# A change to a kernel

A Trainium2 kernel in raw Bass. Each change is traced through the code before it is run; then its result is given, and at the end why.

## The inputs

From the reference program:

~~~python
D_MODEL = 1024
BATCH = 1
SEQ = 256
DEPTH = 2
DEC_BATCH = 8
DEC_SEQ = 1
PAST_LEN = 2048
PAGE_SIZE = 128
H_RET = 4
DK_RET = 128
DV_RET = 256
H_GDN = 4
DK_GDN = 128
DV_GDN = 256
CONV_W = 4
H_X = 4
HD_X = 256
N_MEM = 256
D_FF = 2816
CHUNK = 64
ROPE_BASE = 10000.0
EPS = 1e-6
RET_QK = H_RET * DK_RET
RET_V = H_RET * DV_RET
GDN_QK = H_GDN * DK_GDN
GDN_V = H_GDN * DV_GDN
CONV_DIM = 2 * GDN_QK + GDN_V
X_W = H_X * HD_X
_W_IN_SIZES = (RET_QK, RET_QK, RET_V, RET_V, CONV_DIM, GDN_V, H_GDN, H_GDN, X_W, 3 * D_MODEL)
W_IN_DIM = sum(_W_IN_SIZES)
W_IN_SPLITS = tuple(sum(_W_IN_SIZES[:i]) for i in range(1, len(_W_IN_SIZES)))
kernel_name = 'hybrid_retention_gdn_memory_decoder_step'
~~~

The reference program's inputs, by name, type and shape:

~~~text
x_prompt: float32 [1, 256, 1024]
x_sample: float32 [8, 1, 1024]
mem_prompt: float32 [1, 256, 1024]
state_ret: float32 [2, 8, 4, 128, 256]
state_gdn: float32 [2, 8, 4, 128, 256]
state_conv: float32 [2, 8, 3, 2048]
cache_mem_k: float32 [2, 8, 256, 4, 256]
cache_mem_v: float32 [2, 8, 256, 4, 256]
norm_ffn1_pre: float32 [2, 1024]
norm_ffn1_post: float32 [2, 1024]
ffn1_w_in: float32 [2, 1024, 5632]
ffn1_w_out: float32 [2, 2816, 1024]
norm_mix_pre: float32 [2, 1024]
norm_mix_post: float32 [2, 1024]
w_in: float32 [2, 1024, 10248]
gdn_conv_w: float32 [2, 4, 2048]
gdn_a_log: float32 [2, 4]
gdn_dt_bias: float32 [2, 4]
gdn_norm: float32 [2, 256]
norm_mem: float32 [2, 1024]
w_mem_k: float32 [2, 1024, 1024]
w_mem_v: float32 [2, 1024, 1024]
w_branch_ret: float32 [2, 1024, 1024]
w_branch_gdn: float32 [2, 1024, 1024]
w_branch_mem: float32 [2, 1024, 1024]
w_out: float32 [2, 1024, 1024]
norm_ffn2_pre: float32 [2, 1024]
norm_ffn2_post: float32 [2, 1024]
ffn2_w_in: float32 [2, 1024, 5632]
ffn2_w_out: float32 [2, 2816, 1024]
~~~

## The kernel

This version passes the check below. Parts that the changes do not touch are left out, as marked.

~~~python
from contextlib import ExitStack
import numpy as np
import concourse.bass as bass
from concourse import mybir
F32 = mybir.dt.float32
F32R = mybir.dt.float32r
ALU = mybir.AluOpType
ACT = mybir.ActivationFunctionType
AX = mybir.AxisListType
P = 128
L = 2
D = 1024
KT = D // P
SEQ, NS = 256, 8
# ... lines 15 to 17 left out
H = 4
DK, DV = 128, 256
NM = 256
# ... lines 21 to 26 left out
PHASES = [("mv", 4, 2), ("f1i", 22, 2), ("f1o", 16, 0), ("mk", 4, 2), ("mq", 4, 2),
# ... lines 28 to 33 left out
        self.name, self.groups, self.tiles, self.c0, self.m0, self.base = name, groups, tiles, c0, m0, base
        self.peel = last
def plan():
    found, c, m, uses = {}, 0, 0, [0] * 4
    for k, (name, groups, tiles) in enumerate(PHASES):
        after = PHASES[k + 1][2] if k + 1 < len(PHASES) else None
# ... lines 40 to 45 left out
        else:
            for b in range(2):
                uses[b] += groups // 4
    return found, uses
PLAN, BANK_USES = plan()
# ... lines 51 to 57 stand in the diff
                                        ("gkn",), ("gqd",))) for x in (f"rd{g}", f"rS{g}") + more]
         + ["gd0", "rn0", "rn1", "gd1", "gbr0", "gG0", "gQ0", "gd2", "gbr1", "gG1", "gQ1", "gd3", "gT0", "gT1"]
         + [x for g in range(LEVELS) for x in (f"gy{g}0", f"gy{g}1", f"gt{g}0", f"gt{g}1")
# ... lines 61 to 76 stand in the diff
              "conv_s gsq gqr gqk tail cso bcd gexp geb dm dme g_at "
              "gvb gvn0d gsg gvb1 gvn1d gqd gS_out gof g2sq glr o_gdn ").split()
def build(nc, x_prompt, x_sample, mem_prompt, state_ret, state_gdn, state_conv, cache_mem_k, cache_mem_v,
# ... lines 80 to 84 left out
    ctx = ExitStack()
    with ctx:
        def sb(name, shape, dt=F32):
            return ctx.enter_context(nc.sbuf_tensor(name, shape, dt))
        def sem(name):
            return ctx.enter_context(nc.semaphore(name))
# ... lines 91 to 98 left out
        ident, swap, tri, ones = (sb(n, [P, P]) for n in ("ident", "swap", "tri", "ones"))
# ... lines 100 to 106 left out
        acc, rt = sb("acc", [P, T]), sb("rt", [P, T])
# ... lines 108 to 115 left out
        mx, msum = sb("mx", [P, 8]), sb("msum", [P, 8])
        sall, pts = sb("sall", [P, 2, 4 * NS]), sb("pts", [P, KT, NS])
# ... lines 118 to 131 left out
        def at(name, offset, shape, dt=F32):
            with ExitStack() as own:
                if offset:
                    own.enter_context(nc.sbuf_tensor(name + "_below", [P, offset // 4], F32))
                return own.enter_context(nc.sbuf_tensor(name, shape, dt))
# ... lines 137 to 143 stand in the diff
        xnat = at("xnat", 0, [P, 3, D])
        yout = at("yout", 0, [P, 3, D])
# ... lines 146 to 149 left out
        mqt = at("mqt", 0, [P, KT, T])
        pt = at("pt", 8448, [P, H, 2, SEQ])
        mkn = at("mkn", 16896, [P, 2, D])
        prob = at("prob", 33792, [P, 8, NM])
        qst = at("qst", 58880, [32 + NS, D], F32R)
# ... lines 155 to 157 left out
        oh = at("oh", 16896, [P, KT, T], F32R)
        ol = at("ol", 25344, [P, KT, T], F32R)
        rot = at("rot", 41984, [P, KT, T])
        rvt = at("rvt", 50432, [P, KT, T])
# ... lines 162 to 191 left out
        mh = at("mh", 0, [P, KT, T], F32R)
# ... lines 193 to 199 stand in the diff
        split_done = [sem(f"split_done{s}") for s in range(2)]
        group_done = [sem(f"group_done{s}") for s in range(2)]
        first_done = sem("first_done")
        bank_free = [sem(f"bank_free{b}") for b in range(4)]
# ... lines 204 to 211 stand in the diff
        state_kd = sem("state_kd")
        state_stored, out_stored = sem("state_stored"), sem("out_stored")
        mk_stored, mv_stored, ret_stored, conv_stored = sem("mk_stored"), sem("mv_stored"), sem("ret_stored"), sem("conv_stored")
        gdn_stored = sem("gdn_stored")
        inv_t, inv_y = sem("inv_t"), sem("inv_y")
        wab_loaded, scr_loaded = sem("wab_loaded"), sem("scr_loaded")
        const_loaded = sem("const_loaded")
        tables_loaded, mem_saved, mem_loaded = sem("tables_loaded"), sem("mem_saved"), sem("mem_loaded")
        pro_mem, pro_pe, pro_dve, pro_act = sem("pro_mem"), sem("pro_pe"), sem("pro_dve"), sem("pro_act")
        hidden = sem("hidden")
        order_act, order_dve, waits_passed = sem("order_act"), sem("order_dve"), sem("waits_passed")
        M = {n: sem(n) for n in MILESTONES}
# ... lines 224 to 226 left out
        class Order:
# ... lines 228 to 236 left out
            def apart(self, ins):
                self.n += 1
                ins.then_inc(self.own, 1)
            def wait(self):
                self.e.wait_ge(self.own, self.n)
        def each_group(e, l, name, body, after=None, groups=None):
            ph = PLAN[name]
            if after or groups:
                for g in groups or range(ph.groups):
                    body(ph, g // 4, g % 4)
                    if after:
                        after(g)
                return
            whole = (ph.groups - ph.peel) // 4
            if whole > 1:
                with e.Fori(0, whole) as i:
                    for u in range(4):
                        body(ph, i, u)
            else:
                whole = 0
            for g in range(4 * whole, ph.groups):
                body(ph, g // 4, g % 4)
        def passed(e):
            e.sem_inc(waits_passed, 1)
        def norm_wait(e, l, name, n):
            e.wait_ge(M[name], l * 3 + n)
# ... lines 263 to 266 left out
            return l * HALF + ph.c0 // 2 + 2 * i + u // 2
# ... lines 268 to 281 stand in the diff
        @block.sync
        def _(sp):
# ... lines 284 to 352 left out
        def _(pool):
# ... lines 354 to 385 left out
            with pool.Fori(0, L) as l:
# ... lines 387 to 425 left out
                pool.wait_ge(M["xn3"], 2 * (l + 1))
                passed(pool)
                pool.dma_start(y[:, :, 0:NM], mem_t).then_inc(mem_loaded, 16)
                for s, n in ((mk_stored, 1), (mv_stored, 1), (ret_stored, 1), (gdn_stored, 1), (conv_stored, 2), (state_stored, 2 * NS)):
                    pool.wait_ge(s, (l + 1) * (16 * n))
                pool.wait_ge(M["ab_in"], l + 1)
                pool.wait_ge(M["merged"], KT * (l + 1))
        @block.tensor
        def _(pe):
            start_at_one(pe, aux_free + bank_free + group_done)
            pe.wait_ge(const_loaded, 16 * 20)
            for k in range(KT):
# ... lines 438 to 441 left out
                pe.transpose(proj[k % 4][:, SEQ:T], xnat[0:NS, 2, k * P:(k + 1) * P], ident[0:NS, 0:NS]).then_inc(pro_pe, 1)
# ... lines 443 to 453 left out
            for j in range(16):
                mm = pe.transpose(proj[1][:, j * 8:(j + 1) * 8], crow[:, j * P:(j + 1) * P], ident[0:8, 0:8])
            mm.then_inc(pro_pe, 1)
            pe.wait_ge(pro_dve, 15)
            for j in range(2):
                mm = pe.transpose(proj[2][:, j * 2:(j + 1) * 2], nrow[:, j * P:(j + 1) * P], ident[0:L, 0:L])
# ... lines 460 to 470 stand in the diff
                    n = use(l, ph, i, u)
                    if branch and u % 2:
                        pe.wait_ge(M[branch], l + 1)
                    pe.wait_ge(split_done[s], n + 2)
                    if ph.tiles:
                        for t in range(2):
                            bank = 2 * s + t
                            pe.wait_ge(bank_free[bank], bank_use(l, ph, i, u, bank) + 1)
# ... lines 479 to 500 left out
                    else:
                        bank = u // 2
                        o = proj[bank][:, 0:T]
                        if u % 2 == 0:
                            pe.wait_ge(bank_free[bank], bank_use(l, ph, i, u, bank) + 1)
# ... lines 506 to 512 left out
                            mm = pe.matmul(o, b_, high[:, kk, :], start=False, stop=(kk == FT - 1))
# ... lines 514 to 521 stand in the diff
                o = begin(l, name)
                if tiles[0][1].shape[0] <= 32:
                    passed(pe)
                for col, src in tiles:
                    n = src.shape[0]
                    mm = pe.transpose(o[0:src.shape[1], col // 512, col % 512:col % 512 + n], src, ident[0:n, 0:n])
                end(mm, name)
            with pe.Fori(0, L) as l:
                def ready(name):
                    pe.wait_ge(M[name], l + 1)
                def second(name, s):
                    pe.wait_ge(M[name], 2 * l + s + 1)
                def halves(name):
                    def wait(k):
                        if k % 4 == 0:
                            pe.wait_ge(M[name], 2 * l + k // 4 + 1)
                    return wait
                def hidden_tiles(n):
                    def wait(kk):
                        if kk in (0, HKT, FT - 1):
                            pe.wait_ge(hidden, (2 * l + n) * FT + {0: HKT, HKT: FT - 1, FT - 1: FT}[kk])
# ... lines 543 to 555 stand in the diff
                        if g == 0:
                            ready("mkt_all")
                        turn(l, f"mkt{g}", [(j * P, mkt[:, j, g * P:(g + 1) * P]) for j in range(KT)])
# ... lines 559 to 567 left out
                products(l, "mq", xh, xl, after=keys_and_decays, early=halves("xn2"))
                def spread(b):
                    o = begin(l, f"qb{b}")
                    for z in range(2):
# ... lines 572 to 615 stand in the diff
                    b = VALUES.get((g, t))
# ... lines 617 to 770 left out
                def decays(s):
                    mats = [(q, 2 * s + q // 2, q % 2) for q in range(4)]
                    o = begin(l, f"gbr{s}")
                    for q, h, c in mats:
                        pe.matmul(o[:, 0, q * P:(q + 1) * P], gb[:, c, h:h + 1].broadcast_to([P, P]), tri[:], start=True, stop=True)
                    for q, h, c in mats:
                        mm = pe.matmul(o[:, 1, q * P:(q + 1) * P], gb[:, c, 4 + h:5 + h].broadcast_to([P, P]), ident[:],
                                       start=True, stop=True)
                    end(mm, f"gbr{s}")
                    for step, other in (("gG", 4), ("gQ", 0)):
                        o = begin(l, f"{step}{s}")
                        for q, h, c in mats:
                            mm = pe.matmul(o[:, 0, q * P:(q + 1) * P], qkvt[:, 4 + h, c * P:(c + 1) * P],
                                           qkvt[:, other + h, c * P:(c + 1) * P], start=True, stop=True)
                        end(mm, f"{step}{s}")
# ... lines 786 to 886 left out
                products(l, "gz", xh, xl, after=outputs_after, mid=outputs_middle)
                products(l, "g1", xh, xl)
                ready("o_gdn")
                products(l, "b1", ohd, old)
# ... lines 891 to 908 stand in the diff
        SQ0 = {"f1o": 0, "out": 8, "f2o": 16}
# ... lines 910 to 924 left out
        def _(act):
# ... lines 926 to 934 left out
            def split(l, slot, n, size, up=None):
                act.wait_ge(raw_loaded[slot], 16 * (n + 1))
                if up is not None:
                    act.wait_ge(up_loaded[slot], 16 * (l * 22 + up + 1))
                act.wait_ge(group_done[slot], n + 1)
                act.copy(wh[:, slot, 0:size], raw[:, slot, 0:size]).then_inc(hi_done[slot], 1)
            def stream(l, name, tile=None, after=None, groups=None):
                def body(ph, i, u):
                    if tile:
                        order.fresh()
                        tile(ph, i, u)
                    size, up = two_on(name, ph, i, u)
                    split(l, u % 2, use(l, ph, i, u) + 1, size, up)
                each_group(act, l, name, body, after, groups)
# ... lines 949 to 970 left out
            def copied(l, out, func=ACT.Copy, done=None):
                def tile(ph, i, u):
                    for t in range(2):
                        bank = tile_wait(act, l, ph, i, u, t)
                        dst = out(4 * i + u, t)
                        order(act.activation(dst, proj[bank][:, 0:dst.shape[-1]], func))
                        act.sem_inc(bank_free[bank], 1)
                        if done:
                            act.sem_inc(M[done], 1)
                return tile
            def squares(l):
                def tile(ph, i, u):
                    if not ph.tiles and u % 2 == 0:
                        return
                    for t in range(2 if ph.tiles else 1):
                        slot = t if ph.tiles else u // 2
                        n = 4 * i + u if ph.tiles else i
                        bank = tile_wait(act, l, ph, i, u, t)
# ... lines 989 to 992 left out
            def scale_memory(layer):
                for k in range(KT):
                    order.apart(act.activation(memh[:, k, :], y[:, k, 0:NM], ACT.Copy, scale=gains[:, k, bass.ds(layer + 12, 1)]))
                order.wait()
                act.sem_inc(M["memhi"], 1)
# ... lines 998 to 1001 left out
            with act.Fori(0, L) as l:
                def ready(name):
                    act.wait_ge(M[name], l + 1)
                def second(name, s):
                    act.wait_ge(M[name], 2 * l + s + 1)
                def tell(name):
                    act.sem_inc(M[name], 1)
                def root(name, out):
                    o = take(act, l, name)
                    order(act.activation(rt[:], o[:, 0, 0:T], ACT.Sqrt, bias=epst[:], scale=1.0 / D))
                    release(act, name)
                    tell(out)
                def square_x(n):
                    norm_wait(act, l, "x_half", n)
                    order(act.activation(sqw[:, 0:4, :], x[:, 0:4, :], ACT.Square))
# ... lines 1017 to 1023 stand in the diff
                        order(act.copy(xh[:, c, :], y[:, c, :]))
                        tell(out)
                order.fresh()
                values = copied(l, lambda g, t: mvn[:, t, g * 256:(g + 1) * 256])
# ... lines 1028 to 1034 stand in the diff
                tell("mvn")
# ... lines 1036 to 1065 stand in the diff
                        order(act.activation(abt[:, 2], abt[:, 2], ACT.Ln, bias=ones[:, 0:1]))
                        order(act.activation(gb[:, :, 4:8], gb[:, :, 4:8], ACT.Sigmoid))
                        tell("ab_exp")
                stream(l, "rqk", after=attend)
                stream(l, "rv")
                def conv_input(ph, i, u):
                    for t in range(2):
                        bank = tile_wait(act, l, ph, i, u, t)
# ... lines 1074 to 1076 left out
                        act.sem_inc(bank_free[bank], 1)
# ... lines 1078 to 1170 left out
                stream(l, "gz", copied(l, lambda g, t: gzs[:, 2 * g + t, :], ACT.Silu), after=prompt_roots)
                tell("gates_in")
                stream(l, "g1", copied(l, lambda g, t: g1s[:, 2 * g + t, :], ACT.Sigmoid))
                tell("gates_in")
# ... lines 1175 to 1190 stand in the diff
            tt, ts_, stt = dve.tensor_tensor, dve.tensor_scalar, dve.scalar_tensor_tensor
# ... lines 1192 to 1223 left out
            dve.sem_inc(M["x_half"], 1)
            dve.sem_inc(M["x1"], 1)
# ... lines 1226 to 1241 stand in the diff
                order(tt(low, src, high.bitcast(F32), ALU.subtract))
            def hidden_tile(l, first):
                def tile(ph, i, u):
                    j = 4 * i + u
                    bank = tile_wait(dve, l, ph, i, u, 1)
                    dve.wait_ge(gate_ready, l * ACT_TILES + GATE0[ph.name] + j + 1)
                    order(tt(tmpf[:], proj[bank][:, 0:T], gate[:, u % 2, :], ALU.mult))
                    dve.sem_inc(bank_free[bank], 1)
# ... lines 1250 to 1253 left out
            def result_tile(l, gain, done):
                def tile(ph, i, u):
                    if not ph.tiles and u % 2 == 0:
                        return
                    for t in range(2 if ph.tiles else 1):
                        j = 2 * (4 * i + u) + t if ph.tiles else 2 * i + u // 2
                        slot = t if ph.tiles else u // 2
                        bank = tile_wait(dve, l, ph, i, u, t)
                        dve.wait_ge(sq_ready, l * 24 + SQ0[ph.name] + j + 1)
                        order(ts_(y[:, j, :], proj[bank][:, 0:T], gl[:, j, gain:gain + 1], None, ALU.mult))
                        order(tt(acc[:], acc[:], sqt[:, slot, :], ALU.add))
                        dve.sem_inc(bank_free[bank], 1)
                        dve.sem_inc(sq_used[slot], 1)
                        if isinstance(i, int) and j == KT - 1:
                            dve.sem_inc(M[done], 1)
                return tile
            def copy_tile(l, out):
                def tile(ph, i, u):
                    for t in range(2):
                        bank = tile_wait(dve, l, ph, i, u, t)
                        dst = out(4 * i + u, t)
                        order(cp(dst, proj[bank][:, 0:dst.shape[-1]]))
                        dve.sem_inc(bank_free[bank], 1)
                return tile
            def merge_tile(l, first, mid=None):
                def tile(ph, i, u):
                    if u % 2 == 0:
                        return
                    for t in range(2):
# ... lines 1283 to 1286 left out
                        dve.sem_inc(bank_free[bank], 1)
# ... lines 1288 to 1293 left out
            def split_memory(n):
                dve.wait_ge(M["memhi"], n)
                for k in range(KT):
                    order.apart(stt(meml[:, k, :], y[:, k, 0:NM], gmem[:, k, :], memh[:, k, :].bitcast(F32), ALU.mult, ALU.subtract))
                order.wait()
                dve.sem_inc(M["mem_split"], 1)
# ... lines 1300 to 1304 left out
            dve.wait_ge(M["stz"], 2)
            with dve.Fori(0, L) as l:
                def ready(name):
                    dve.wait_ge(M[name], l + 1)
                def second(name, s):
                    dve.wait_ge(M[name], 2 * l + s + 1)
                def tell(name):
                    dve.sem_inc(M[name], 1)
                def flat(name):
                    return take(dve, l, name)[:].rearrange("p a b -> p (a b)")
# ... lines 1315 to 1324 left out
                def per_head(row):
                    return row.rearrange("p (h b) -> p h b", b=NS).unsqueeze(2).broadcast_to([P, H, 2, NS])
# ... lines 1327 to 1338 stand in the diff
                        if k == 3:
                            order.wait()
                            tell("y_half")
                    order.wait()
# ... lines 1343 to 1345 left out
                    for c, name in ((slice(0, 4), "xh_half"), (slice(4, 8), "xh_all")):
                        norm_wait(dve, l, name, n)
# ... lines 1348 to 1354 stand in the diff
                        order(tt(x[:, c, :], x[:, c, :], y[:, c, :], ALU.add))
# ... lines 1356 to 1365 left out
                norm_x(1, 0, lambda: stream(l, "mv", groups=(2,)))
# ... lines 1367 to 1373 stand in the diff
                stream(l, "mk", groups=(1,))
                norm_x(2, 2, lambda: stream(l, "mk", groups=(2,)))
                stream(l, "mk", groups=(3,))
                def keys_and_decays(g):
# ... lines 1378 to 1382 left out
                    elif g == 2:
# ... lines 1384 to 1386 left out
                        release(dve, "gab")
                        tell("ab_in")
                        order(tt(abt[:, 0], gb[:, :, 0:4], dtb[:, l, :].unsqueeze(1).broadcast_to([P, 3, H]), ALU.add))
                        order(ts_(abt[:, 1], abt[:, 0], -1.0, None, ALU.mult))
                        order(tt(abt[:, 1], abt[:, 0], abt[:, 1], ALU.min))
                        tell("ab_neg")
                stream(l, "mq", copy_tile(l, lambda g, t: mqt[:, 2 * g + t, :]), after=keys_and_decays)
                tell("mqt")
                def score(b):
                    o = flat(f"qb{b}")
                    for m in range(2):
                        slot = unit_wait(dve, l, 2 * b + m)
                        for h in range(H):
                            order.apart(dve.tensor_tensor_reduce(junk[:, h, :], sring[:, slot, h * DV:(h + 1) * DV], o[:, h * DV:(h + 1) * DV],
                                                           1.0, 0.0, ALU.mult, ALU.add, sall[:, m, 4 * b + h:4 * b + h + 1]))
# ... lines 1402 to 1454 stand in the diff
                        dve.wait_ge(conv_ready, l * 16 + j + 1)
                        r = qkvt[:, j, 0:SEQ]
                        order(ts_(r, full[:, t, 0:SEQ], cwl[:, j, 0:1], None, ALU.mult))
# ... lines 1458 to 1557 left out
                def prepare_delta(g):
# ... lines 1559 to 1604 left out
                    elif g == 7:
# ... lines 1606 to 1610 left out
                        order.wait()
                        tell("rof")
                stream(l, "x2", merge_tile(l, True), after=prepare_delta)
# ... lines 1614 to 1623 left out
                def decays(s):
# ... lines 1625 to 1642 left out
                def gated(tiles):
                    for j in tiles:
                        dve.wait_ge(M["rgs"], l * KT + j + 1)
                        order(tt(tmpf[:], rgs[:, j, :], rout[:, j, :], ALU.mult))
# ... lines 1647 to 1670 stand in the diff
                    gam, beta = per_head(egb[:, 0:H * NS]), per_head(egb[:, H * NS:])
                    q_old, k_old = (gds[:, k].rearrange(four, d=2) for k in range(2))
                    order.apart(tt(q_old, q_old, gam, ALU.mult))
# ... lines 1674 to 1747 left out
                def second_chunk(g):
# ... lines 1749 to 1753 left out
                    elif g == 1:
# ... lines 1755 to 1760 left out
                        order.wait()
# ... lines 1762 to 1765 left out
                def finish_prompt(g):
                    if g == 0:
# ... lines 1768 to 1770 left out
                        dve.wait_ge(M["gates_in"], 2 * l + 1)
# ... lines 1772 to 1783 left out
                dve.wait_ge(M["gates_in"], 2 * l + 2)
                passed(dve)
                def merge_delta(ph, i, u):
                    for t in range(2):
                        j = 2 * (4 * i + u) + t
                        bank = tile_wait(dve, l, ph, i, u, t)
                        order(tt(tmpf[:], proj[bank][:, 0:T], g1s[:, j, :], ALU.mult))
                        dve.sem_inc(bank_free[bank], 1)
                        order(tt(y[:, j, :], y[:, j, :], tmpf[:], ALU.add))
                        parts(mh[:, j, :], ml[:, j, :], y[:, j, :])
# ... lines 1794 to 1800 stand in the diff
                order(cp(gmem[:], gains[:, :, bass.ds((l + 1) % L + 12, 1)]))
# ... lines 1802 to 1808 stand in the diff
                passed(dve)
# ... lines 1810 to 1816 stand in the diff
    ident = np.eye(P, dtype=np.float32)
    swap = ident[(i + 64) % P]
# ... lines 1819 to 1830 left out
    scale = DK ** -0.5
# ... lines 1832 to 1862 left out
~~~

## The check

Each version is built for the chip and then run in the instruction-level simulator with its race detector on. The run must end, and the outputs must be finite and agree with the reference within bounds. A version can fail by a data race, a semaphore race, a deadlock, NaN or inf, wrong values, a read of memory that it has not written, or a refusal by the build. The simulator fills memory that was never written with NaN and refuses most reads of bytes that still belong to an earlier tile. The race detector takes semaphore waits and drains, with what follows from them, as order. Queue order serves between TensorE's matmuls and transposes, except in the row-tile case below; on another engine it does not order a compute instruction's write after an earlier compute instruction's read, whatever the distance. It also counts as data races, when nothing orders them, two engines on one PSUM bank and 32-partition quadrant, reads included; two matmuls from different row tiles of one tiling mode into one bank and quadrant; and two Pool instructions in which different Q7 cores both read or both write the same 16 partitions, the cores being counted from each operand's start partition. A wait on an engine's compute instruction covers its earlier compute instructions. Most reads of SBUF or PSUM bytes last written under another tensor's name are refused, padding included.

## Change 1, to the kernel above

~~~diff
--- before.py
+++ after.py
@@ -51,7 +51,7 @@
 LEVELS = 6
 VALUES = {(2, 1): 0, (3, 0): 1, (4, 0): 2, (4, 1): 3, (5, 1): 4, (6, 0): 5, (7, 0): 6, (7, 1): 7}
 STEPS = (["n1", "p1", "n2", "mkt0", "mkt1", "gab"]
-         + ["ms0", "ms1", "mqs", "qb0", "mpt0", "mpt1", "qb1", "mo0", "mo1", "qb2", "qb3", "qb4", "qb5", "qb6", "qb7"]
+         + ["mqs", "ms0", "qb0", "ms1", "mpt0", "qb1", "qb2", "mpt1", "qb3", "mo0", "qb4", "mo1", "qb5", "qb6", "qb7"]
          + ["smt", "rw0", "rw1", "spt", "rw2", "rw3", "sv0", "rkn", "rvn0", "sv1", "rvn1", "rs0", "sv2", "sv3", "rs1", "rks",
             "sv4", "ro0", "ro1", "sv5", "rst", "rvs", "gcs", "sv6", "sv7", "rqd"]
          + [x for g, more in enumerate((("gcol", "gev"), ("gct0", "gct1"), ("gn0", "gn1"), ("gn2", "gn3"), ("gvn0",), ("gvn1",),
@@ -61,16 +61,23 @@
             + {0: ("gkS",), 1: ("gus",), 3: ("gx1", "gmt")}.get(g, (f"gx{g - 2}",))]
          + ["gv0", "gx4", "gS0", "go0", "gks", "gx5", "gv1", "gx6", "go1", "gS1", "gx7", "gm0", "gm1"]
          + ["p2", "n3", "p3"])
-PAIR, AUX_USES = {}, [0, 0]
-pair = 1
+ONE_BANK = ("n1 n2 n3 p1 p2 p3 gab smt spt rks gcs rqd gcol gev gqd gkS gmt "
+            + " ".join(f"{n}{k}" for n in ("sv", "rd", "gd") for k in range(NS)) + " "
+            + " ".join(f"{n}{s}" for n in ("gG", "gQ", "gT") + tuple(f"gy{g}" for g in range(LEVELS)) for s in range(2))).split()
+PLACE, AUX_USES, AUX_FULL = {}, [0] * 4, [0] * 4
+bank = 0
 for step in STEPS:
-    pair = 1 - pair
-    PAIR[step] = pair, AUX_USES[pair]
-    AUX_USES[pair] += 1
+    wide = 1 if step in ONE_BANK else 2
+    bank = 0 if bank + wide > 4 else bank
+    PLACE[step] = bank, wide, AUX_USES[bank:bank + wide], AUX_FULL[bank]
+    AUX_FULL[bank] += 1
+    for b in range(bank, bank + wide):
+        AUX_USES[b] += 1
+    bank = (bank + wide) % 4
 K_UNIT, V_UNIT, R_UNIT, D_UNIT, E_UNIT, NUNIT = 0, 2 * NS, 4 * NS, 5 * NS, 6 * NS, 7 * NS
 SRING = 4
 ROWS = 72
-MILESTONES = ("mem_split x1 sq1 ssq1 rt1 xn1 sqp1 rtp1 x2 sq2 ssq2 rt2 xn2 sqp2 rtp2 x3 sq3 ssq3 rt3 xn3 sqp3 rtp3 "
+MILESTONES = ("sq ssq rt sqp rtp mem_split x1 xn1 x2 xn2 x3 xn3 "
               "mvn mkt_all mkn1 ab_in ab_neg ab_exp gb_done mqt mmx mpe mpr mpT mqs sall smx stz rprod gprod gu gkst rgs "
               "spe spr sptd glr_prompt gates_in gsqt conv_p "
               "x_half sq_half y_half y_all xh_half xh_all memhi o_mem merged rraw rot rvt rkd rvn rvsd rp rS_out rof rsq rlr o_ret "
@@ -137,7 +144,7 @@
         hh = at("hh", 0, [P, FT, T], F32R)
         hl = at("hl", FT * T * 4, [P, FT, T], F32R)
         meml = at("meml", 2 * FT * T * 4, [P, KT, NM], F32R)
-        memh = at("memh", 54656, [P, KT, NM], F32R)
+        memh = at("memh", 54784, [P, KT, NM], F32R)
         mvn = at("mvn", 62976, [P, 2, D])
         mkt = at("mkt", 25088, [P, KT, NM])
         sqw = at("sqw", 29184, [P, KT, T])
@@ -193,7 +200,7 @@
         ml = at("ml", KT * T * 4, [P, KT, T], F32R)
         sb("zone", [P, ZONE // 4])
         proj = [ctx.enter_context(nc.psum_tensor(f"proj{b}", [P, 512], F32)) for b in range(4)]
-        aux = [ctx.enter_context(nc.psum_tensor(f"aux{b}", [P, 2, 512], F32)) for b in range(2)]
+        aux = ctx.enter_context(nc.psum_tensor("aux", [P, 4, 512], F32))
         raw_loaded = [sem(f"raw_loaded{s}") for s in range(2)]
         up_loaded = [sem(f"up_loaded{s}") for s in range(2)]
         hi_done = [sem(f"hi_done{s}") for s in range(2)]
@@ -204,8 +211,8 @@
         gate_ready, gate_used = sem("gate_ready"), [sem(f"gate_used{s}") for s in range(2)]
         sq_ready, sq_used = sem("sq_ready"), [sem(f"sq_used{s}") for s in range(2)]
         conv_ready, conv_used = sem("conv_ready"), [sem(f"conv_used{s}") for s in range(2)]
-        aux_full = [sem(f"aux_full{b}") for b in range(2)]
-        aux_free = [sem(f"aux_free{b}") for b in range(2)]
+        aux_full = [sem(f"aux_full{b}") for b in range(4)]
+        aux_free = [sem(f"aux_free{b}") for b in range(4)]
         unit_loaded = [sem(f"unit_loaded{s}") for s in range(SRING)]
         unit_used = [sem(f"unit_used{s}") for s in range(SRING)]
         state_new = sem("state_new")
@@ -268,14 +275,14 @@
         def bank_use(l, ph, i, u, b):
             k = 2 * i + u // 2 if ph.tiles else i
             return l * NBANK[b] + ph.base[b] + k
-        def step_of(name):
-            return PAIR[name]
         def take(e, l, name):
-            b, k = step_of(name)
-            e.wait_ge(aux_full[b], l * AUX_USES[b] + k + 1)
-            return aux[b]
+            b, wide, _, k = PLACE[name]
+            e.wait_ge(aux_full[b], l * AUX_FULL[b] + k + 1)
+            return aux[:, b:b + wide, :]
         def release(e, name):
-            e.sem_inc(aux_free[step_of(name)[0]], 1)
+            b, wide, _, _ = PLACE[name]
+            for n in range(b, b + wide):
+                e.sem_inc(aux_free[n], 1)
         def unit_wait(e, l, n):
             e.wait_ge(unit_loaded[n % SRING], 16 * (l * (NUNIT // SRING) + n // SRING + 1))
             return n % SRING
@@ -460,11 +467,12 @@
             mm.then_inc(pro_pe, 1)
             pe.wait_ge(pro_dve, 19)
             def begin(l, name):
-                b, k = step_of(name)
-                pe.wait_ge(aux_free[b], l * AUX_USES[b] + k + 1)
-                return aux[b]
+                b, wide, uses, _ = PLACE[name]
+                for n in range(wide):
+                    pe.wait_ge(aux_free[b + n], l * AUX_USES[b + n] + uses[n] + 1)
+                return aux[:, b:b + wide, :]
             def end(mm, name):
-                mm.then_inc(aux_full[step_of(name)[0]], 1)
+                mm.then_inc(aux_full[PLACE[name][0]], 1)
             def products(l, name, high, low, kind="", after=None, branch=None, groups=None, mid=None, inner=None, early=None):
                 def group(ph, i, u):
                     s = u % 2
@@ -514,8 +522,8 @@
                         mm.then_inc(group_done[s], 1)
                 passed(pe)
                 each_group(pe, l, name, group, after, groups or (range(PLAN[name].groups) if mid or inner else None))
-            def total(l, name, ready):
-                pe.wait_ge(M[ready], l + 1)
+            def total(l, name, summed):
+                norm_wait(pe, l, summed, int(name[1]))
                 o = begin(l, name)
                 end(pe.matmul(o[:, 0, 0:T], ones[:], acc[:], start=True, stop=True), name)
             def turn(l, name, tiles):
@@ -543,13 +551,13 @@
                     return wait
                 ready("mem_split")
                 products(l, "mv", memh, meml, "natural", groups=(0, 1, 2))
-                total(l, "n1", "ssq1")
+                total(l, "n1", "ssq")
                 products(l, "mv", memh, meml, "natural", groups=(3,))
                 products(l, "f1i", xh, xl, early=halves("xn1"))
                 products(l, "f1o", hh, hl, early=hidden_tiles(0))
-                total(l, "p1", "sqp1")
+                total(l, "p1", "sqp")
                 products(l, "mk", memh, meml, groups=(0, 1, 2))
-                total(l, "n2", "ssq2")
+                total(l, "n2", "ssq")
                 products(l, "mk", memh, meml, groups=(3,))
                 def keys_and_decays(g):
                     if g < 2:
@@ -572,44 +580,50 @@
                         mm = pe.matmul(o[:, z, :], selr[0:32 + NS, b:b + 1].broadcast_to([32 + NS, P]), qst[:, z * 512:(z + 1) * 512],
                                        start=True, stop=True)
                     end(mm, f"qb{b}")
+                def memory_scores(s):
+                    o = begin(l, f"ms{s}")
+                    for hd in range(2):
+                        for t in range(2):
+                            for d in range(2):
+                                j = 2 * (2 * s + hd) + d
+                                mm = pe.matmul(o[:, hd, t * 256:(t + 1) * 256], mqt[:, j, t * P:(t + 1) * P], mkt[:, j, :],
+                                               start=(d == 0), stop=(d == 1))
+                    end(mm, f"ms{s}")
+                def memory_turn(s):
+                    second("mpr", s)
+                    turn(l, f"mpt{s}", [(hd * 512 + m * 256 + t * P, prob[:, 4 * s + 2 * hd + t, m * P:(m + 1) * P])
+                                        for hd in range(2) for m in range(2) for t in range(2)])
+                def memory_values(s):
+                    second("mpT", s)
+                    o = begin(l, f"mo{s}")
+                    for hd in range(2):
+                        h = 2 * s + hd
+                        for dt in range(2):
+                            for m in range(2):
+                                mm = pe.matmul(o[:, hd, dt * 256:(dt + 1) * 256], mvn[:, m, h * 256 + dt * P:h * 256 + (dt + 1) * P],
+                                               pt[:, h, m, :], start=(m == 0), stop=(m == 1))
+                    end(mm, f"mo{s}")
                 def attend(g):
                     if g == 0:
                         ready("mqt")
-                        for s in range(2):
-                            o = begin(l, f"ms{s}")
-                            for hd in range(2):
-                                for t in range(2):
-                                    for d in range(2):
-                                        j = 2 * (2 * s + hd) + d
-                                        mm = pe.matmul(o[:, hd, t * 256:(t + 1) * 256], mqt[:, j, t * P:(t + 1) * P], mkt[:, j, :],
-                                                       start=(d == 0), stop=(d == 1))
-                            end(mm, f"ms{s}")
                         turn(l, "mqs", [(j * P, mqt[:, j, SEQ:T]) for j in range(KT)])
+                        memory_scores(0)
                     elif g == 1:
                         ready("mqs")
                         spread(0)
+                        memory_scores(1)
                     elif g == 2:
-                        for s in range(2):
-                            second("mpr", s)
-                            turn(l, f"mpt{s}", [(hd * 512 + m * 256 + t * P, prob[:, 4 * s + 2 * hd + t, m * P:(m + 1) * P])
-                                                for hd in range(2) for m in range(2) for t in range(2)])
+                        memory_turn(0)
                         spread(1)
                     else:
-                        for s in range(2):
-                            second("mpT", s)
-                            o = begin(l, f"mo{s}")
-                            for hd in range(2):
-                                h = 2 * s + hd
-                                for dt in range(2):
-                                    for m in range(2):
-                                        mm = pe.matmul(o[:, hd, dt * 256:(dt + 1) * 256], mvn[:, m, h * 256 + dt * P:h * 256 + (dt + 1) * P],
-                                                       pt[:, h, m, :], start=(m == 0), stop=(m == 1))
-                            end(mm, f"mo{s}")
                         spread(2)
+                        memory_turn(1)
                 products(l, "rqk", xh, xl, after=attend)
                 def spread_rest(g):
                     spread(3 + g)
-                    if g == 3:
+                    if g < 2:
+                        memory_values(g)
+                    elif g == 3:
                         spread(7)
                 products(l, "rv", xh, xl, after=spread_rest)
                 def values(g, t, k):
@@ -891,18 +905,18 @@
                 def merged_tiles(k):
                     pe.wait_ge(M["merged"], l * KT + k + 1)
                 products(l, "out", mh, ml, early=merged_tiles)
-                total(l, "p2", "sqp2")
-                total(l, "n3", "ssq3")
+                total(l, "p2", "sqp")
+                total(l, "n3", "ssq")
                 products(l, "f2i", xh, xl, early=halves("xn3"))
                 products(l, "f2o", hh, hl, early=hidden_tiles(1))
-                total(l, "p3", "sqp3")
+                total(l, "p3", "sqp")
             for t in range(3):
                 n = P if t < 2 else NS
                 pe.wait_ge(M["x1"], L + 1)
                 if t == 2:
                     pe.wait_ge(pro_dve, 20)
                 for k in range(KT):
-                    mm = pe.transpose(aux[t % 2][0:n, k // 4, (k % 4) * P:(k % 4 + 1) * P], x[:, k, t * P:t * P + n], ident[:])
+                    mm = pe.transpose(aux[0:n, 2 * (t % 2) + k // 4, (k % 4) * P:(k % 4 + 1) * P], x[:, k, t * P:t * P + n], ident[:])
                 mm.then_inc(pro_pe, 1)
         ACT_TILES = 22 * 2 + 16
         GATE0 = {"f1i": 0, "x2": 22, "x0": 30, "f2i": 38}
@@ -1017,7 +1031,7 @@
                     tell("sq_half")
                     ready(f"x{n}")
                     order(act.activation(sqw[:, 4:8, :], x[:, 4:8, :], ACT.Square))
-                    tell(f"sq{n}")
+                    tell("sq")
                 def high_parts(n):
                     for c, y_in, out in ((slice(0, 4), "y_half", "xh_half"), (slice(4, 8), "y_all", "xh_all")):
                         norm_wait(act, l, y_in, n)
@@ -1028,7 +1042,7 @@
                 stream(l, "mv", values, groups=(0,))
                 square_x(1)
                 stream(l, "mv", values, groups=(1,))
-                root("n1", "rt1")
+                root("n1", "rt")
                 stream(l, "mv", values, groups=(2,))
                 high_parts(1)
                 stream(l, "mv", values, groups=(3,))
@@ -1036,30 +1050,30 @@
                 stream(l, "f1i", through(l, ACT.Silu, "first"))
                 stream(l, "f1o", squares(l))
                 order.fresh()
-                root("p1", "rtp1")
+                root("p1", "rtp")
                 keys = copied(l, lambda g, t: mkt[:, 2 * g + t, :])
                 stream(l, "mk", keys, groups=(0,))
                 square_x(2)
                 stream(l, "mk", keys, groups=(1,))
-                root("n2", "rt2")
+                root("n2", "rt")
                 stream(l, "mk", keys, groups=(2,))
                 high_parts(2)
                 stream(l, "mk", keys, groups=(3,))
                 tell("mkt_all")
                 stream(l, "mq")
                 def attend(g):
-                    if g == 0:
-                        for s in range(2):
-                            second("mmx", s)
-                            o = take(act, l, f"ms{s}")
-                            for q in range(4):
-                                order.apart(act.activation(prob[:, 4 * s + q, :], o[:, q // 2, (q % 2) * 256:(q % 2 + 1) * 256], ACT.Exp,
-                                                     bias=mx[:, 4 * s + q:4 * s + q + 1], scale=DV ** -0.5,
-                                                     accum_out=msum[:, 4 * s + q:4 * s + q + 1]))
-                            order.wait()
-                            release(act, f"ms{s}")
-                            tell("mpe")
-                    elif g == 1:
+                    if g < 2:
+                        s = g
+                        second("mmx", s)
+                        o = take(act, l, f"ms{s}")
+                        for q in range(4):
+                            order.apart(act.activation(prob[:, 4 * s + q, :], o[:, q // 2, (q % 2) * 256:(q % 2 + 1) * 256], ACT.Exp,
+                                                 bias=mx[:, 4 * s + q:4 * s + q + 1], scale=DV ** -0.5,
+                                                 accum_out=msum[:, 4 * s + q:4 * s + q + 1]))
+                        order.wait()
+                        release(act, f"ms{s}")
+                        tell("mpe")
+                    elif g == 2:
                         ready("ab_neg")
                         order(act.activation(abt[:, 2], abt[:, 1], ACT.Exp))
                         order(act.activation(abt[:, 3, 0], alog[:, l], ACT.Exp))
@@ -1175,16 +1189,16 @@
                 stream(l, "b1")
                 stream(l, "out", squares(l))
                 order.fresh()
-                root("p2", "rtp2")
+                root("p2", "rtp")
                 square_x(3)
-                root("n3", "rt3")
+                root("n3", "rt")
                 high_parts(3)
                 act.wait_ge(mem_loaded, 16 * (l + 1))
                 scale_memory((l + 1) % L)
                 stream(l, "f2i", through(l, ACT.Silu, "first"))
                 stream(l, "f2o", squares(l))
                 order.fresh()
-                root("p3", "rtp3")
+                root("p3", "rtp")
         @block.vector
         def _(dve):
             order = Order(dve, order_dve)
@@ -1226,16 +1240,16 @@
             def split(l, slot, n, size):
                 dve.wait_ge(hi_done[slot], n + 1)
                 dve.tensor_sub(wl[:, slot, 0:size], raw[:, slot, 0:size], wh[:, slot, 0:size].bitcast(F32)).then_inc(split_done[slot], 1)
-            def stream(l, name, tile=None, after=None, groups=None, first=None):
+            def stream(l, name, tile=None, after=None, groups=None):
                 def body(ph, i, u):
                     if tile:
                         order.fresh()
                         tile(ph, i, u)
-                    if first:
-                        first(4 * i + u)
+                    if after:
+                        after(4 * i + u)
                     size, _ = two_on(name, ph, i, u)
                     split(l, u % 2, use(l, ph, i, u) + 1, size)
-                each_group(dve, l, name, body, after, groups)
+                each_group(dve, l, name, body, None, groups or (range(PLAN[name].groups) if after else None))
                 order.fresh()
             def parts(high, low, src):
                 order(cp(high, src))
@@ -1327,12 +1341,12 @@
                 def sum_x(n):
                     norm_wait(dve, l, "sq_half", n)
                     order(dve.tensor_reduce(acc[:], sqw[:, 0:4, :].rearrange("p k t -> p t k"), AX.X, ALU.add))
-                    ready(f"sq{n}")
+                    norm_wait(dve, l, "sq", n)
                     order(dve.tensor_reduce(tmpf[:], sqw[:, 4:8, :].rearrange("p k t -> p t k"), AX.X, ALU.add))
                     order(tt(acc[:], acc[:], tmpf[:], ALU.add))
-                    tell(f"ssq{n}")
+                    tell("ssq")
                 def norm_x(n, gain, between=None):
-                    ready(f"rt{n}")
+                    norm_wait(dve, l, "rt", n)
                     order(dve.reciprocal(rt[:], rt[:]))
                     for k in range(KT):
                         order.apart(stt(y[:, k, :], x[:, k, :], gl[:, k, gain:gain + 1], rt[:], ALU.mult, ALU.mult))
@@ -1348,7 +1362,7 @@
                         order(tt(xl[:, c, :], y[:, c, :], xh[:, c, :].bitcast(F32), ALU.subtract))
                         tell(f"xn{n}")
                 def add_result(n, nxt):
-                    ready(f"rtp{n}")
+                    norm_wait(dve, l, "rtp", n)
                     order(dve.reciprocal(rt[:], rt[:]))
                     for c in (slice(0, 4), slice(4, 8)):
                         order(tt(y[:, c, :], y[:, c, :], rt[:].unsqueeze(1).broadcast_to([P, 4, T]), ALU.mult))
@@ -1367,7 +1381,7 @@
                 stream(l, "mv", groups=(3,))
                 stream(l, "f1i", hidden_tile(l, True))
                 order(dve.memset(acc[:], 0.0))
-                stream(l, "f1o", result_tile(l, 1, "sqp1"))
+                stream(l, "f1o", result_tile(l, 1, "sqp"))
                 add_result(1, "x2")
                 stream(l, "mk", groups=(0,))
                 sum_x(2)
@@ -1402,53 +1416,61 @@
                         order.wait()
                         dve.sem_inc(unit_used[slot], 1)
                     release(dve, f"qb{b}")
+                def largest(s):
+                    o = flat(f"ms{s}").rearrange("p (q m) -> p q m", m=NM)
+                    order(dve.tensor_reduce(mx[:, 4 * s:4 * s + 4], o, AX.X, ALU.max))
+                    order(ts_(mx[:, 4 * s:4 * s + 4], mx[:, 4 * s:4 * s + 4], -DV ** -0.5, None, ALU.mult))
+                    tell("mmx")
+                def normalised(s):
+                    second("mpe", s)
+                    order(dve.reciprocal(msum[:, 4 * s:4 * s + 4], msum[:, 4 * s:4 * s + 4]))
+                    order(tt(prob[:, 4 * s:4 * s + 4, :], prob[:, 4 * s:4 * s + 4, :],
+                             msum[:, 4 * s:4 * s + 4].unsqueeze(2).broadcast_to([P, 4, NM]), ALU.mult))
+                    tell("mpr")
+                def turned(s):
+                    order(cp(pt[:, 2 * s:2 * s + 2].rearrange("p h m t -> p (h m t)"), flat(f"mpt{s}")))
+                    release(dve, f"mpt{s}")
+                    tell("mpT")
+                def attended(s):
+                    o = flat(f"mo{s}").rearrange("p (j t) -> p j t", j=4)
+                    parts(oh[:, 4 * s:4 * s + 4, 0:SEQ], ol[:, 4 * s:4 * s + 4, 0:SEQ], o)
+                    release(dve, f"mo{s}")
                 def attend(g):
                     if g == 0:
-                        for s in range(2):
-                            o = flat(f"ms{s}").rearrange("p (q m) -> p q m", m=NM)
-                            order(dve.tensor_reduce(mx[:, 4 * s:4 * s + 4], o, AX.X, ALU.max))
-                            order(ts_(mx[:, 4 * s:4 * s + 4], mx[:, 4 * s:4 * s + 4], -DV ** -0.5, None, ALU.mult))
-                            tell("mmx")
-                        order(dve.memset(qst[:].bitcast(F32), 0.0))
                         o = flat("mqs")[0:NS, :]
                         order(cp(qst[0:NS], o))
                         order(tt(qst[32:32 + NS], o, qst[0:NS].bitcast(F32), ALU.subtract))
                         release(dve, "mqs")
                         tell("mqs")
+                        largest(0)
                     elif g == 1:
-                        for s in range(2):
-                            second("mpe", s)
-                            order(dve.reciprocal(msum[:, 4 * s:4 * s + 4], msum[:, 4 * s:4 * s + 4]))
-                            order(tt(prob[:, 4 * s:4 * s + 4, :], prob[:, 4 * s:4 * s + 4, :],
-                                     msum[:, 4 * s:4 * s + 4].unsqueeze(2).broadcast_to([P, 4, NM]), ALU.mult))
-                            tell("mpr")
+                        normalised(0)
                         score(0)
+                        largest(1)
                     elif g == 2:
-                        for s in range(2):
-                            order(cp(pt[:, 2 * s:2 * s + 2].rearrange("p h m t -> p (h m t)"), flat(f"mpt{s}")))
-                            release(dve, f"mpt{s}")
-                            tell("mpT")
+                        turned(0)
+                        normalised(1)
+                        score(1)
+                    else:
                         ready("ab_exp")
                         order(stt(abt[:, 0], abt[:, 0], 0.0, abt[:, 2], ALU.max, ALU.add))
                         order(stt(gb[:, :, 0:4], abt[:, 0], -1.0, abt[:, 3, 0:1].broadcast_to([P, 3, H]), ALU.mult, ALU.mult))
                         tell("gb_done")
-                        score(1)
-                    else:
-                        dve.wait_ge(mk_stored, 16 * (l + 1))
-                        for s in range(2):
-                            o = flat(f"mo{s}").rearrange("p (j t) -> p j t", j=4)
-                            parts(oh[:, 4 * s:4 * s + 4, 0:SEQ], ol[:, 4 * s:4 * s + 4, 0:SEQ], o)
-                            release(dve, f"mo{s}")
                         score(2)
+                        turned(1)
                 stream(l, "rqk", copy_tile(l, lambda g, t: rot[:, 2 * g + t, :]), after=attend)
                 tell("rraw")
                 def score_rest(g):
                     score(3 + g)
-                    if g == 3:
+                    if g < 2:
+                        if g == 0:
+                            dve.wait_ge(mk_stored, 16 * (l + 1))
+                        attended(g)
+                    elif g == 3:
+                        tell("rvt")
                         score(7)
+                        tell("sall")
                 stream(l, "rv", copy_tile(l, lambda g, t: rvt[:, 2 * g + t, :]), after=score_rest)
-                tell("rvt")
-                tell("sall")
                 def conv_tile(ph, i, u):
                     for t in range(2):
                         j = 2 * (4 * i + u) + t
@@ -1647,24 +1669,22 @@
                         parts(oh[:, j, :], ol[:, j, :], tmpf[:])
                 def finish_retention(g):
                     read_delta(g)
-                    if g == 0:
+                    if g == 1:
+                        dve.wait_ge(conv_stored, 32 * (l + 1))
+                        decays(0)
                         ready("rlr")
                         order(tt(rout[:].rearrange(v4, d=2), rout[:].rearrange(v4, d=2), r4[:].unsqueeze(2).broadcast_to([P, H, 2, T]), ALU.mult))
-                    elif g == 1:
-                        dve.wait_ge(conv_stored, 32 * (l + 1))
-                        decays(0)
-                        gated((0, 1))
                     elif g == 2:
                         decays(1)
-                        gated((2, 3, 4, 5))
-                    else:
-                        gated((6, 7))
-                        tell("o_ret")
+                        gated((0, 1, 2, 3))
+                    elif g == 3:
                         for s in range(2):
                             order(cp(t_m[s][:].rearrange("p q m -> p (q m)"), take(dve, l, f"gT{s}")[:, 0, :]))
                             release(dve, f"gT{s}")
                             masked(s, 1)
                             dve.sem_inc(inv_t, 1)
+                        gated((4, 5, 6, 7))
+                        tell("o_ret")
                 stream(l, "rg", after=finish_retention)
                 os, us = ov[:, :, SEQ:T].rearrange(four, d=2), gus[:].rearrange(four, d=2)
                 def sample_outputs():
@@ -1794,7 +1814,7 @@
                         tell("merged")
                 stream(l, "b1", merge_delta)
                 order(dve.memset(acc[:], 0.0))
-                stream(l, "out", result_tile(l, 3, "sqp2"))
+                stream(l, "out", result_tile(l, 3, "sqp"))
                 add_result(2, "x3")
                 sum_x(3)
                 norm_x(3, 4)
@@ -1802,7 +1822,7 @@
                 split_memory(l + 2)
                 stream(l, "f2i", hidden_tile(l, False))
                 order(dve.memset(acc[:], 0.0))
-                stream(l, "f2o", result_tile(l, 5, "sqp3"))
+                stream(l, "f2o", result_tile(l, 5, "sqp"))
                 add_result(3, "x1")
                 dve.wait_ge(mv_stored, 16 * (l + 1))
                 dve.wait_ge(gdn_stored, 16 * (l + 1))
@@ -1810,7 +1830,7 @@
             for t in range(3):
                 n = P if t < 2 else NS
                 dve.wait_ge(pro_pe, 20 + t)
-                order(cp(yout[0:n, t, :], aux[t % 2][0:n].rearrange("p a b -> p (a b)")))
+                order(cp(yout[0:n, t, :], aux[0:n, 2 * (t % 2):2 * (t % 2) + 2, :].rearrange("p a b -> p (a b)")))
                 dve.sem_inc(pro_dve, 1)
 def launch_arrays(inputs):
     i = np.arange(P)
~~~

### Trace

1. Hunks in order.
   - STEPS: the memory-attention steps are interleaved.
   - `PLACE` replaces `PAIR`: four single aux banks, with `AUX_USES` and `AUX_FULL` per bank. MILESTONES folds the numbered sq/ssq/rt/sqp/rtp names into five.
   - `memh` moves from 54656 to 54784.
   - `aux` becomes one `[P, 4, 512]` tensor, with four `aux_full` and four `aux_free`.
   - `take`, `release`, `begin`, `end` use `PLACE`. `total` uses `norm_wait`.
   - PE `attend` is split into `memory_scores`, `memory_turn`, `memory_values`, with the values moved into `rv`.
   - The final transposes and `yout` copies index the new aux.
   - ACT: renamed milestones; exponentials of s=0 and s=1 in groups 0 and 1; ab_exp in group 2.
   - DVE: `after` runs before the split. `attend` is split, and `dve.memset(qst[:].bitcast(F32), 0.0)` goes away. `tell("rvt")` and `tell("sall")` move into group 3 of `rv`. `finish_retention` is re-spread.

2. Bank placement by hand. n1, p1, n2 take banks 0, 1, 2. mkt0 is wide at bank 3, so it wraps to 0-1; mkt1 takes 2-3 and gab takes 0. mqs takes 1-2. ms0 would start at 3 and wraps to 0-1. Then qb0 2-3, ms1 0-1, mpt0 2-3, qb1 0-1, qb2 2-3, mpt1 0-1, qb3 2-3, mo0 0-1, qb4 2-3, mo1 0-1, qb5 2-3, qb6 0-1, qb7 2-3. PE issues mqs, ms0 | qb0, ms1 | mpt0, qb1 | qb2, mpt1 | qb3, mo0 | qb4, mo1 | and so on, which is the STEPS order.

3. Do the counts agree? `end` increments only `aux_full` of the first bank, and `take` waits `l * AUX_FULL[b] + k + 1` with k counted per first bank. `release` increments every bank of the step, and `begin` waits on each bank with its own use number, starting from the 1 given by `start_at_one`. A new full on bank b cannot come before the release of the last use of b. PSUM: 4 proj banks plus 4 aux banks is 8, the limit the Trainium skill gives for PSUM banks per partition. The printed ONE_BANK bodies that show an output, `total` and gG/gQ, use `o[:, 0, ...]`; gbr uses index 1 and is not listed. The other one-bank bodies are left out.

4. Does the interleaving close a cycle? DVE body(g) runs the tile, then `after(g)`, then the split for use+1 of that slot, which is group g+2. PE reaches attend(g) after group g, so after(g) on DVE may need attend(g) or attend(g+1), but nothing behind group g+2.
   - Group 0: ms0 needs bank 1, freed by the mqs release, the first work in DVE attend(0). ACT attend(0) needs mmx 1 from `largest(0)`.
   - Group 1: PE qb0 needs 2-3 (mqs, mkt1). ms1 needs 0-1, released by ACT after exp of ms0. DVE `normalised(0)` needs mpe 1, then qb0, then ms1. All are available.
   - Group 2: mpt0 needs mpr 1 and the qb0 release. qb1 needs the ms1 release from ACT attend(1), fed by mmx 2 of DVE attend(1).
   - Group 3: qb2 needs the mpt0 release. mpt1 needs mpr 2 and the qb1 release, both from DVE attend(2). DVE then needs ab_exp, told in ACT attend(2).
   - `rv` groups 0 and 1: mo0 needs mpT 1 and the mpt1 release; mo1 needs mpT 2 and the mo0 release.
   These close. Other `after` bodies, such as `prepare_delta`, are partly left out.

5. Merged milestones: `norm_wait` waits `l * 3 + n`. sq, ssq, rt, sqp, rtp are each told once for n = 1, 2, 3 in a layer, so layer 0 ends at 3 and layer 1 starts with 4. In `result_tile` the tell fires only at j == 7, from `isinstance(i, int)`. No disagreement. Semaphores change by +4 and 15 names become 5, a net fall.

6. `attended(0)` writes oh and ol (16896 to 33792) over mkn and mkt. `mk_stored` is waited before it, and the mkt reads in ms0 and ms1 precede mo0 on PE, whose full `flat` waits on. Closed. prob ends at 41984, exactly where rot starts. `score` order 0 to 7 is kept, so unit numbers are unchanged. `finish_retention` multiplies rout by r4 in group 1, before `gated` starts in group 2.

7. Who writes qst now? The shape is `[32 + NS, D]` = 40 partitions by 1024 fp32, bytes 58880 to 62976. The remaining printed writes are `order(cp(qst[0:NS], o))`, rows 0 to 7, and `order(tt(qst[32:32 + NS], ...))`, rows 32 to 39. Rows 8 to 31 were zeroed by the removed memset, and the diff adds no other writer.

8. Are rows 8 to 31 read? `spread(b)` issues `pe.matmul(o[:, z, :], selr[0:32 + NS, b:b + 1].broadcast_to([32 + NS, P]), qst[:, z * 512:(z + 1) * 512], ...)`. The moving operand spans all 40 partitions, so rows 8 to 31 are read on every spread, first at qb0 in layer 0. Whether selr is zero there affects the product, not the fact of the read.

9. What is in those bytes? `memh` is `[P, 8, 256]` fp32, 8192 bytes. At its new offset it spans 54784 to 62976 on all partitions, so it covers the whole of qst. meml ends at 46464 + 8192 = 54656, so the 128-byte shift is just what makes memh reach the end of qst; the old one ended at 62848. `scale_memory` writes memh on ACT, and `mk` reads it earlier in the layer. The shift therefore makes the padding finite, and with zero selector rows the numbers could come out right on the chip.

10. Does finite padding satisfy the check? Most reads of SBUF or PSUM bytes last written under another tensor's name are refused, padding included. Rows 8 to 31 carry memh's name, or rvt's nowhere here, since rvt ends at 58880. An intermediate zone tensor in the left-out lines would also be another name, and with the 40-row operand only a write through qst would cure it. No printed write does so after the removal.

11. Remaining places: the final transposes use `aux[0:n, 2 * (t % 2) + k // 4, ...]`, planes 0-1 and 2-3, and the `yout` copies read the same planes. t=2 reuses 0-1 behind `pro_dve` 20. `tell("rvt")` comes after tile 3 of `rv`, and `sall` after score(7). Both close.

12. The ring counts, the group interleaving and the merged milestones close on the printed lines. The certain fault is the first `spread(0)` in layer 0, whose 40-row qst operand includes 24 rows that qst never wrote and that hold memh's data. It does not depend on the schedule and comes before any output. The forecast is a refused read of another tensor's bytes.

Verdict before the run: it reads memory that it has not written, or goes out of bounds (chance of passing: 7 in 100).

### Result

The version read memory that it had not written, or went out of bounds.

~~~text
RuntimeError: Attempt to read data for sbuf tensor qst (id: 96) accessed memory that's potentially conflicting with
  - memh (line 143, 
~~~

## Trying a fix

Steps 7 to 10 found this fault. The message names `qst` (id 96) as read and `memh`, line 143, as the conflicting tensor; it is cut there. The first `spread(0)` reads rows 8 to 31, which need a write through `qst` before `mqs` is told.

~~~diff
--- before.py
+++ after.py
@@ -1439,4 +1439,5 @@
                     if g == 0:
                         o = flat("mqs")[0:NS, :]
+                        order(dve.memset(qst[:].bitcast(F32), 0.0))
                         order(cp(qst[0:NS], o))
                         order(tt(qst[32:32 + NS], o, qst[0:NS].bitcast(F32), ALU.subtract))
~~~

The memset gives all 40 rows a write under `qst`, and the two value writes follow it. The `mqs` wait in `flat` stands before it and covers the PE reads of `memh` by `mk`; `tell("mqs")` still follows all three writes. No space, bank or semaphore count changes. The remaining risk is a second fault in the moved attention, the shifted `memh` or the re-spread left-out bodies, which the early refusal may have hidden. Chance of passing: 78 in 100.

The patched version passed the check.

The run confirms that zeroing `qst` under its own name cures the fault in the simulator; the patched version was not run on a chip. The memset now stands between the wait for `mqs` and its release. "No space, bank or semaphore count changes" is likely false for `order_dve`, which a further `order(...)` likely raises.

## Why change 1 failed

The deciding rule is the check's: most reads of bytes last written under another tensor's name are refused, padding included. Before the change, `order(dve.memset(qst[:].bitcast(F32), 0.0))` in DVE's `attend(0)` gave all 40 rows a write as `qst` ahead of the two value writes, after the waits for `ms0` and `ms1`.

On a chip (not run) the padding would hold memory activations in place of zeros. That does no harm if `selr` is zero on rows 8 to 31, but its contents are left out, so chip harm is unsettled.

The trace in hindsight. The forecast was right, and steps 7 to 10 decided it. The bank sequence of step 2 and the byte sums of steps 6 and 9 recount correctly. Steps 3 and 4 rest partly on left-out bodies: the remaining one-bank steps, `start_at_one` and `prepare_delta`. The patched version keeps the new placement, interleaving and merged milestones and adds only the memset, so its pass settles those doubts for the simulator; no run tested those hunks alone. Step 9's remark that the numbers could come out right on a chip rests on unprinted `selr`. Step 12's words that the fault "comes before any output" are not shown: `tell("mvn")` and `tell("mkt_all")` come earlier in layer 0, and the code that stores the outputs is left out. The refusal does not depend on it.

To carry over. When a change removes a memset, compare the bytes still written under that tensor's name with all the bytes that each later operand reads, padding rows included. What is left over is either another tensor's data or memory that was never written.
